# A change to a kernel

A Trainium2 kernel in raw Bass. Each change is traced through the code before it is run; then its result is given, and at the end why.

## The inputs

From the reference program:

~~~python
D_MODEL = 1024
BATCH = 1
SEQ = 256
DEPTH = 1
HEAD_DIM = 64
NSA_HEADS = 8
NSA_GROUPS = 2
NSA_HPG = NSA_HEADS // NSA_GROUPS
CMP_LEN = 32
CMP_STRIDE = 16
CMP_HIDDEN = 256
SEL_BLOCK = 64
SEL_TOPN = 16
WINDOW = 512
SB_HEADS = 8
Q_BLOCK = 128
ROPE_THETA = 10000.0
PEER_HEADS = 8
PEER_NKEYS = 128
PEER_N_EXPERTS = PEER_NKEYS * PEER_NKEYS
PEER_QDIM = 256
PEER_TOPK = 16
PEER_CHUNK = 128
EPS = 1e-6
NEG = -1e30
NSA_W = NSA_HEADS * HEAD_DIM
KV_W = NSA_GROUPS * HEAD_DIM
SB_W = SB_HEADS * HEAD_DIM
IN_WIDTH = NSA_W + 6 * KV_W + 3 * NSA_HEADS + 3 * SB_W + 2 * D_MODEL
kernel_name = "hybrid_nsa_stickbreaking_peer_block"
_drawn_inputs = setup_inputs
def setup_inputs(seed: int = 0) -> dict:
    key = jax.random.key(seed)
    ks = jax.random.split(key, 20)
    f = jnp.float32
    nrm = lambda k, shape, sc: jax.random.normal(k, shape, f) * sc
    L = DEPTH
    return {
        "x": nrm(ks[0], (BATCH, SEQ, D_MODEL), 1.0),
        "norm1_g": 1.0 + nrm(ks[1], (L, D_MODEL), 0.02),
        "w_in": nrm(ks[2], (L, D_MODEL, IN_WIDTH), D_MODEL ** -0.5),
        "q_norm_g": 1.0 + nrm(ks[3], (L, HEAD_DIM), 0.02),
        "k_norm_g": 1.0 + nrm(ks[4], (L, 3, HEAD_DIM), 0.02),
        "cmp_pos_k": nrm(ks[5], (L, CMP_LEN, HEAD_DIM), 0.1),
        "cmp_pos_v": nrm(ks[6], (L, CMP_LEN, HEAD_DIM), 0.1),
        "cmp_k_w1": nrm(ks[7], (L, CMP_LEN * HEAD_DIM, CMP_HIDDEN), (CMP_LEN * HEAD_DIM) ** -0.5),
        "cmp_k_w2": nrm(ks[8], (L, CMP_HIDDEN, HEAD_DIM), CMP_HIDDEN ** -0.5),
        "cmp_v_w1": nrm(ks[9], (L, CMP_LEN * HEAD_DIM, CMP_HIDDEN), (CMP_LEN * HEAD_DIM) ** -0.5),
        "cmp_v_w2": nrm(ks[10], (L, CMP_HIDDEN, HEAD_DIM), CMP_HIDDEN ** -0.5),
        "w_branch_nsa": nrm(ks[11], (L, NSA_W, D_MODEL), NSA_W ** -0.5),
        "w_branch_sb": nrm(ks[12], (L, SB_W, D_MODEL), SB_W ** -0.5),
        "w_out": nrm(ks[13], (L, D_MODEL, D_MODEL), D_MODEL ** -0.5),
        "norm2_g": 1.0 + nrm(ks[14], (L, D_MODEL), 0.02),
        "peer_w_query": nrm(ks[15], (L, D_MODEL, PEER_HEADS * PEER_QDIM), D_MODEL ** -0.5),
        "peer_subkeys": nrm(ks[16], (L, 2, PEER_NKEYS, PEER_QDIM // 2), (PEER_QDIM // 2) ** -0.5),
        "peer_u": nrm(ks[17], (L, PEER_N_EXPERTS, D_MODEL), D_MODEL ** -0.5),
        "peer_v": nrm(ks[18], (L, PEER_N_EXPERTS, D_MODEL), 0.5),
    }
def setup_inputs(seed=0):
    import zlib
    import numpy as np
    out = dict(_drawn_inputs(seed))
    spreads = {}
    factors = {'q_norm_g': 4.612, 'k_norm_g': 5.526, 'cmp_pos_k': 2.995}
    for name, (base, spread) in spreads.items():
        noise = np.random.default_rng([zlib.crc32(name.encode()), seed]).standard_normal(out[name].shape)
        drawn = base * np.exp(spread * noise) if base else spread * noise
        out[name] = __import__('jax').numpy.asarray(drawn.astype(out[name].dtype))
    for name, factor in factors.items():
        out[name] = (out[name] * factor).astype(out[name].dtype)
    return out
~~~

## The kernel

This version passes the check below. Parts that the changes do not touch are left out, as marked.

~~~python
from contextlib import ExitStack
import numpy as np
import concourse.bass as bass
from concourse import mybir
F32 = mybir.dt.float32
F32R = mybir.dt.float32r
U32 = mybir.dt.uint32
ALU = mybir.AluOpType
ACT = mybir.ActivationFunctionType
AXX = mybir.AxisListType.X
P = 128
D = 1024
T = 256
TB = T // P
KT = D // P
# ... lines 16 to 34 left out
T_WQ = 62
N_PRE = 78
N_ALL = N_PRE + 2 * NBLK
RING = 4
SPLIT = 3
UNROLL = 12
WARM = 3
ROUTER = 62
NGRP = T // 4
HALF = NBLK // 2
EARLY = 7
TILES_KEYS, TILES_PAIRS = 14, 25
TILES_NUMBERS = ROUTER - 2 - TILES_KEYS - TILES_PAIRS
PARAMS = dict(g2=8, qg=64, kgc=64, kgs=128, posk=16, posv=16, w2k=128, w2v=128, subk=256, gw=192)
CONSTS = dict(cos=128, sin=128, cosc=64, sinc=64, tri=128, ones=128, mask=384 + 2 * NC_, msb=384, hasc=1, fold=32)
KEPT = dict(ident=128, iota=128, iota16=16, g1=8)
def offsets(table):
    out, at = {}, 0
    for k, n in table.items():
        out[k] = (at, n)
        at += n
    return out, at
PAR, NPAR = offsets(PARAMS)
CST, NCST = offsets(CONSTS)
KEP, NKEP = offsets(KEPT)
def build(nc, x_d, wpre_d, u_d, v_d, par_d, cst_d, kep_d, out_d):
    with ExitStack() as ctx:
        def sb(name, shape, dt=F32):
            return ctx.enter_context(nc.sbuf_tensor(name, shape, dt))
# ... lines 64 to 70 stand in the diff
        lo = sb("lo", [P, SPLIT, 1024], F32R)
        xhi = sb("xhi", [P, 8, T], F32R)
        xlo = sb("xlo", [P, 8, T], F32R)
        auxh = sb("auxh", [P, SPLIT * T], F32R)
        auxl = sb("auxl", [P, SPLIT * T], F32R)
        kep = sb("kep", [P, NKEP])
        eT = sb("eT", [P, 3, T])
        gw2 = sb("gw2", [P, T, 2], F32R)
        same = sb("same", [P, 2, 4, HALF])
        oneA = sb("oneA", [P, 2, 4, 2, HALF], F32R)
        gsum = sb("gsum", [P, HALF, 4])
        oneB = sb("oneB", [P, 2, 4, P], F32R)
        flatA, flatB = (oneA[:, :, :, :, :].rearrange("p q t r k -> p (q t r k)"),
                        oneB[:, :, :, :].rearrange("p q t k -> p (q t k)"))
        flatG = gw2[:, :, :].rearrange("p t r -> p (t r)")
        ohi = [flat[:, z * T:(z + 1) * T] for flat, n in ((flatB, 4), (auxh, 3), (flatG, 1)) for z in range(n)]
# ... lines 87 to 95 stand in the diff
        def carve(n, start=None):
            if start is not None:
                at[0] = start
            a = at[0]
            at[0] += n
            assert at[0] <= NBLK * T
            return big[:, a:a + n]
        h = carve(TB * D).rearrange("p (b d) -> p b d", b=TB)
        par = carve(NPAR)
        cst = carve(NCST)
        def pv(k):
            a, n = PAR[k]
            return par[:, a:a + n]
        def cv_(k):
            a, n = CST[k]
            return cst[:, a:a + n]
        ident = kep[:, KEP["ident"][0]:KEP["ident"][0] + P]
        iota = kep[:, KEP["iota"][0]:KEP["iota"][0] + P]
        iota16 = kep[:, KEP["iota16"][0]:KEP["iota16"][0] + 16]
        g1 = kep[:, KEP["g1"][0]:KEP["g1"][0] + 8]
        xs = carve(TB * D).rearrange("p (b d) -> p b d", b=TB)
        st = carve(64)
        eps = carve(1)
        gcq, gsq = (carve(128).rearrange("p (b d) -> p b d", b=2) for _ in range(2))
        gck, gsk = (carve(256).rearrange("p (b s d) -> p b s d", b=2, s=2) for _ in range(2))
        gcc, gsc = carve(64), carve(64)
# ... lines 122 to 157 left out
        qst = cst[:, 0:1024].rearrange("p (q c) -> p q c", q=2)
        w1 = carve(8 * 1024, start=24576).rearrange("p (n c) -> p n c", n=8)
        sc = carve(4096, start=23040)
# ... lines 161 to 179 left out
        hi_done = sem("hi_done")
        lo_done = sem("lo_done")
        tile_used = sem("tile_used")
# ... lines 183 to 185 left out
        def S(name):
            if name not in N:
                N[name] = sem(name)
            return N[name]
        def is_split(n):
            return n not in T_W1
        def splits(n):
            return n - sum(w < n for w in T_W1)
        def slot(n):
            return splits(n) % SPLIT
        def slot_user(n):
            m = n - 1
            while not is_split(m) or splits(m) > splits(n) - SPLIT:
# ... lines 199 to 220 left out
        def _(sp):
# ... lines 222 to 225 left out
            def load(slot, src):
                sp.dma_start(raw[:, slot, :], src).then_inc(loaded[slot], 16)
# ... lines 228 to 234 left out
            for n in range(RING, T_QSB + RING):
                if is_split(n):
                    sp.wait_ge(lo_done, splits(n) - RING + 1)
                    load(splits(n) % RING, wpre_d[n])
                for z in w1_between.get(n, ()):
                    sp.dma_start(w1[:, z, :], wpre_d[T_W1[z]]).then_inc(w1_in[z], 16)
            def stream(src, first, at_, count):
                def one(i, j):
                    sp.wait_ge(lo_done, i * UNROLL + splits(first + at_ + j - RING + 1))
                    load(splits(first + at_ + j) % RING,
# ... lines 245 to 247 left out
            stream(wpre_d, 0, begin, T_WQ + 8 - begin)
# ... lines 249 to 251 left out
            stream(wpre_d, 0, T_WQ + 8, N_PRE - T_WQ - 8)
# ... lines 253 to 255 left out
            sp.wait_ge(tile_used, N_PRE + NBLK + T // 32)
# ... lines 257 to 262 left out
            sp.wait_ge(S("stored"), 16 * len(out_parts_v))
        @block.tensor
        def _(pe):
            def need(n):
                pe.wait_ge(hi_done, splits(n + 1))
                pe.wait_ge(lo_done, splits(n + 1))
            def tposed(n, out, x_ready=None):
                need(n)
                s = slot(n)
                for k in range(KT):
                    if x_ready is not None:
                        pe.wait_ge(S("xlo_ready"), x_ready + k + 1)
                    xh, xl = (xhi[:, k, :], xlo[:, k, :]) if n < T_WQ else (xqh[k], xql[k])
                    wh, wl = hi[:, s, k * P:(k + 1) * P], lo[:, s, k * P:(k + 1) * P]
                    pe.matmul(out, wh, xh, start=(k == 0), stop=False)
                    pe.matmul(out, wh, xl, start=False, stop=False)
                    m = pe.matmul(out, wl, xh, start=False, stop=(k == KT - 1))
                m.then_inc(tile_used, 1)
            def tposed_low_last(n, out):
                s = slot(n)
                pe.wait_ge(hi_done, splits(n + 1))
                xx = [(xhi[:, k, :], xlo[:, k, :]) if n < T_WQ else (xqh[k], xql[k]) for k in range(KT)]
                for k, (xh, xl) in enumerate(xx):
                    wh = hi[:, s, k * P:(k + 1) * P]
                    pe.matmul(out, wh, xh, start=(k == 0), stop=False)
                    pe.matmul(out, wh, xl, start=False, stop=False)
# ... lines 289 to 294 stand in the diff
                s = slot(n)
                for b in range(TB):
                    for kk in range(2):
                        k = 2 * i + kk
                        wh, wl = hi[:, s, kk * 512:kk * 512 + 512], lo[:, s, kk * 512:kk * 512 + 512]
                        xh, xl = xhi[:, k, b * P:(b + 1) * P], xlo[:, k, b * P:(b + 1) * P]
                        pe.matmul(outs[b], xh, wh, start=(k == 0), stop=False)
                        pe.matmul(outs[b], xh, wl, start=False, stop=False)
                        m = pe.matmul(outs[b], xl, wh, start=False, stop=(k == KT - 1))
                m.then_inc(tile_used, 1)
            def transpose_x():
                for b in range(TB):
                    pe.wait_ge(S("xs_ready"), b + 1)
                    for k in range(KT):
                        m = pe.matmul(bank[4 + k // 2][:, (k % 2) * T + b * P:(k % 2) * T + (b + 1) * P],
                                      h[:, b, k * P:(k + 1) * P], xs[:, b, 0:P], start=True, stop=True)
                        if b and k % 2:
                            m.then_inc(S("xT_ready"), 1)
            def transpose_h():
                for k in range(KT):
                    if k % 4 == 0:
                        pe.wait_ge(S("h_sum"), TB * (k // 4 + 1))
                    for b in range(TB):
                        m = pe.transpose(bank[4 + k // 2][:, (k % 2) * T + b * P:(k % 2) * T + (b + 1) * P],
                                         h[:, b, k * P:(k + 1) * P], ident)
                    if k % 2:
# ... lines 321 to 331 left out
            tposed(T_KC, bank[0][:, 0:T], x_ready=0)
            tposed_low_last(T_VC, bank[3][:, 0:T])
            def compress(w, i):
# ... lines 335 to 344 left out
                m.then_inc(tile_used, 1)
            def gate_logits():
                pe.wait_ge(S("gw_split"), 1)
                out = bank[2][0:24, 0:T]
                for k in range(KT):
                    wh, wl = gwh[:, 24 * k:24 * k + 24], gwl[:, 24 * k:24 * k + 24]
                    pe.matmul(out, wh, xhi[:, k, :], start=(k == 0), stop=False)
                    pe.matmul(out, wh, xlo[:, k, :], start=False, stop=False)
                    m = pe.matmul(out, wl, xhi[:, k, :], start=False, stop=(k == KT - 1))
# ... lines 354 to 370 left out
            def qksb_tile(j):
                tposed(T_QSB + j, bank[(0, 3)[j // 2 % 2]][:, j % 2 * T:(j % 2 + 1) * T])
# ... lines 373 to 423 left out
            def scores(p, br):
# ... lines 425 to 432 left out
                for c0, q_, w_ in ((0, slice(0, P), P), (P, slice(P, T), T)):
                    for i, r in enumerate(rows):
                        m = pe.matmul(bank[4 + i][:, c0:c0 + w_], qT[r, p, q_], kT[r, 2 * br + g, 0:w_],
# ... lines 436 to 442 left out
            def sticks(p):
                if p == 0:
                    pe.wait_ge(S("qksb_out"), 4)
                else:
                    pe.wait_ge(S("x_ready"), p)
# ... lines 448 to 452 left out
            def gate_tile(g):
# ... lines 454 to 457 left out
                tposed(T_GATE + g, bank[0][:, 0:T])
# ... lines 459 to 532 left out
            def branch(i):
# ... lines 534 to 539 left out
                s = slot(n)
                for br in range(2):
# ... lines 542 to 544 left out
                    for k in range(4):
                        c0 = (br * 4 + k) * P
                        wh, wl = hi[:, s, c0:c0 + P], lo[:, s, c0:c0 + P]
                        pe.matmul(out, wh, ohi[4 * br + k], start=(k == 0), stop=False)
                        pe.matmul(out, wh, olo[4 * br + k], start=False, stop=False)
                        m = pe.matmul(out, wl, ohi[4 * br + k], start=False, stop=(k == 3))
                m.then_inc(tile_used, 1)
            branch(0)
            for i in range(8):
# ... lines 554 to 560 left out
                s = slot(n)
                three = []
                for b in range(TB):
                    mh, ml = mixh[:, i % 2, b * P:(b + 1) * P], mixl[:, i % 2, b * P:(b + 1) * P]
                    three.append(((mh, hi), (mh, lo), (ml, hi)))
# ... lines 566 to 569 left out
                                m = pe.matmul(bank[2 * b + f][:, :], a_, w_[:, s, f * 512:(f + 1) * 512],
                                              start=(i == 0 and st_ == 0), stop=False)
                else:
                    for f in range(2):
                        for b in range(TB):
                            for st_, (a_, w_) in enumerate(three[b]):
                                m = pe.matmul(bank[2 * b + f][:, :], a_, w_[:, s, f * 512:(f + 1) * 512],
                                              start=False, stop=(st_ == 2))
                            if 2 * f + b < 3:
                                m.then_inc(S("mixed"), 1)
                m.then_inc(tile_used, 1)
            def key_scores(j):
                pe.wait_ge(S("bank45_read"), j + 1)
                if j >= 2:
                    pe.wait_ge(S("sc_out"), j - 1)
                for p_ in range(2):
                    for b in range(TB):
                        c0 = p_ * T + b * P
                        m = pe.matmul(bank[6 + j % 2][:, c0:c0 + P], qst[:, j % 2, c0:c0 + P],
                                      pv("subk")[:, p_ * P:(p_ + 1) * P], start=True, stop=True)
                m.then_inc(S("key_scores"), 1)
            pe.wait_ge(S("mrg_read"), 8)
            transpose_h()
            for i in range(NH):
                if i >= 2:
                    pe.wait_ge(S("bank45_read"), i - 1)
# ... lines 596 to 606 stand in the diff
                    key_scores(i - 1)
            V0 = N_PRE + NBLK
            def loop_need(i, n):
                pe.wait_ge(hi_done, i * UNROLL + splits(n + 1))
                pe.wait_ge(lo_done, i * UNROLL + splits(n + 1))
            def u_tile(i, j, base):
                n, pair = N_PRE + base + j, (base + j) // 2
                if (base + j) % 2 == 0:
                    pe.wait_ge(S("bank45_read"), i * (UNROLL // 2) + (pair + NH - 2))
                loop_need(i, n)
                s = slot(n)
                out = u_bank[pair % 3][:, ((base + j) % 2) * T:((base + j) % 2 + 1) * T]
                for k in range(KT):
                    wh, wl = hi[:, s, k * P:(k + 1) * P], lo[:, s, k * P:(k + 1) * P]
                    pe.matmul(out, wh, xhi[:, k, :], start=(k == 0), stop=False)
                    pe.matmul(out, wh, xlo[:, k, :], start=False, stop=False)
                    m = pe.matmul(out, wl, xhi[:, k, :], start=False, stop=(k == KT - 1))
                m.then_inc(tile_used, 1)
            def g_group(i, j, base):
                g = base + j
                pe.wait_ge(S("oneA_ready"), i * UNROLL + (g + 1))
                pe.wait_ge(S("oneB_ready"), i * UNROLL + (g + 1))
                pe.wait_ge(S("bank67_read"), i * UNROLL + (g + 1))
                for t in range(4):
                    m = pe.matmul(bank[6 + g % 2][:, 2 * t * HALF:2 * (t + 1) * HALF], oneB[:, g % 2, t, :],
                                  oneA[:, g % 2, t, :, :], start=True, stop=True)
                m.then_inc(S("g_ready"), 1)
            pe.wait_ge(S("bank45_read"), NH - 1)
            pe.wait_ge(S("xn_lo"), KT)
            u_tile(0, 0, 0)
            key_scores(NH - 1)
# ... lines 638 to 654 left out
            def v_tile(i, j, base, first=False, parts=None):
                n = V0 + base + j
                s, z = slot(n), n % SPLIT
# ... lines 658 to 660 left out
                for b in range(TB):
# ... lines 662 to 664 left out
                    wh, wl = auxh[:, c0:c0 + P], auxl[:, c0:c0 + P]
                    three = ((wh, hi), (wh, lo), (wl, hi))
                    for st_, (a_, w_) in enumerate(three):
                        for f in range(2):
                            m = pe.matmul(bank[2 * b + f][:, :], a_, w_[:, s, f * 512:(f + 1) * 512],
                                          start=(first and st_ == 0), stop=False, skip_group_check=True)
                m.then_inc(tile_used, 1)
            def last_two():
                for b, c, w in out_parts_v:
                    for j in (NBLK - 2, NBLK - 1):
                        n = V0 + j
                        s, z = slot(n), n % SPLIT
# ... lines 677 to 680 left out
                        wh, wl = auxh[:, c0:c0 + P], auxl[:, c0:c0 + P]
                        for st_, (a_, w_) in enumerate(((wh, hi), (wh, lo), (wl, hi))):
                            m = pe.matmul(bank[2 * b + c // 512][:, c % 512:c % 512 + w], a_, w_[:, s, c:c + w],
                                          start=False, stop=(j == NBLK - 1 and st_ == 2), skip_group_check=True)
# ... lines 685 to 694 left out
        def _(act):
# ... lines 696 to 700 left out
            def split_hi(n):
                act.wait_ge(loaded[splits(n) % RING], 16 * (splits(n) // RING + 1))
                if n >= SPLIT:
                    act.wait_ge(tile_used, slot_user(n) + 1)
                act.activation(hi[:, slot(n), :], raw[:, splits(n) % RING, :], ACT.Copy).then_inc(hi_done, 1)
# ... lines 706 to 711 left out
            def x_hi(k, which):
                act.wait_ge(S("xT_ready"), (which * KT + k) // 2 + 1)
                act.activation(xhi[:, k, :] if which == 0 else xqh[k], bank[4 + k // 2][:, (k % 2) * T:(k % 2 + 1) * T],
                               ACT.Copy, scale=(g1 if which == 0 else pv("g2"))[:, k:k + 1]).then_inc(S("xhi_ready"), 1)
            def xn_hi(k):
                act.wait_ge(S("xn"), k + 1)
                act.activation(xhi[:, k, :], xn[:, k % 2, :], ACT.Copy).then_inc(S("xn_hi"), 1)
# ... lines 719 to 739 left out
            for k in range(KT):
# ... lines 741 to 743 left out
            act.activation(gwh, pv("gw"), ACT.Copy).then_inc(S("gw_hi"), 1)
            for n in (2, 3, 4, 5, 10, 11):
                split_hi(n)
            act.wait_ge(tile_used, T_KV[3] + 1)
# ... lines 748 to 750 left out
            for b in range(TB):
                m = act.activation(vsw[:, b, :], bank[6 + b][:, T:512], ACT.Copy)
            m.then_inc(S("vsw"), 1)
            def hidden_parts(w):
                act.wait_ge(tile_used, T_W1[4 * w + 3] + 1)
                act.activation(hparts[:, w, :], bank[1 + w][:, 0:CH], ACT.Copy).then_inc(S("hid_parts"), 1)
# ... lines 757 to 764 left out
            act.wait_ge(tile_used, T_Q[3] + 1)
# ... lines 766 to 779 left out
            def qksb_out(i):
                act.wait_ge(tile_used, T_QSB + 2 * i + 2)
                dst = (qsbT if i < 2 else ksbT)[:, 2 * (i % 2):2 * (i % 2) + 2, :]
                act.activation(dst, bank[(0, 3)[i % 2]][:, :].rearrange("p (a t) -> p a t", a=2), ACT.Copy,
# ... lines 784 to 787 left out
            act.activation(ghid.rearrange("p (z c) -> p z c", z=4),
                           bank[1][:, CH:CH + P].rearrange("p (z c) -> p z c", z=4)[:, :, 0:30],
                           ACT.Copy).then_inc(S("ghid"), 1)
# ... lines 791 to 794 left out
            act.activation(vcs[0:NC_, :], bank[1][0:NC_, 2 * P:3 * P], ACT.Copy).then_inc(S("vc_out"), 1)
# ... lines 796 to 801 left out
            for s in range(2):
                act.activation(kT[:, 2 * s:2 * s + 2, :], bank[6 + s][:, :].rearrange("p (a t) -> p a t", a=2),
                               ACT.Copy).then_inc(S("qkT_out"), 1)
            act.wait_ge(S("qT_ready"), 1)
            for s in range(2):
                act.activation(qT[:, 2 * s:2 * s + 2, :], bank[4 + s][:, :].rearrange("p (a t) -> p a t", a=2),
                               ACT.Copy).then_inc(S("qkT_out"), 1)
# ... lines 809 to 812 left out
            act.activation(kcT[:, :, 0:NC_], bank[0][:, 0:32].rearrange("p (g c) -> p g c", g=2)[:, :, 0:NC_],
                           ACT.Copy).then_inc(S("kcT_out"), 1)
# ... lines 815 to 824 left out
            def gate_exp(g):
                act.wait_ge(tile_used, T_GATE + g + 1)
# ... lines 827 to 835 left out
            def pT_out(p, i):
# ... lines 837 to 839 left out
                for br in range(2):
                    act.activation(pT[i][:, 384 * br:384 * (br + 1)], bank[6 + br][:, 0:384],
                                   ACT.Copy).then_inc(S("pT_out"), 1)
            def osb_out(p):
                act.wait_ge(S("osb"), p + 1)
                act.activation(oT.rearrange("p (k a) t -> p k a t", k=2)[:, :, p, :],
                               bank[3][:, :].rearrange("p (k t) -> p k t", k=2), ACT.Copy).then_inc(S("osb_out"), 1)
# ... lines 847 to 850 left out
            for p in range(4):
# ... lines 852 to 858 left out
                act.wait_ge(S("x_ready"), p + 1)
# ... lines 860 to 869 left out
            act.wait_ge(S("osb_out"), NH // 2)
            for a, n, high, _ in out_parts:
                act.activation(high.rearrange("p (a t) -> p a t", a=n), oT[:, a:a + n, :], ACT.Copy).then_inc(S("oT_hi"), 1)
            split_hi(T_GATE + 2 * NH + 2)
            gate_exp(2 * NH - 1)
            def gate_sigmoid(i):
                two = gates.rearrange("p (r a) t -> p r a t", r=2)[:, :, i, :]
                if i == 0:
                    act.wait_ge(S("gate_exp"), 16)
                link(act.activation(two, two, ACT.Ln, bias=1.0))
                act.activation(two, two, ACT.Exp, scale=-1.0).then_inc(S("gate_sig"), 1)
            gate_sigmoid(0)
            for i in range(8):
                act.wait_ge(S("merged"), i + 1)
                if i >= 2:
                    act.wait_ge(tile_used, out_tile(i - 2) + 1)
                act.activation(mixh[:, i % 2, :], mrg[:, i % 2, 512:768],
                               ACT.Copy).then_inc(S("mrg_hi"), 1)
                for n in mix_splits(i)[:2]:
                    split_hi(n)
                if i + 1 < 8:
                    gate_sigmoid(i + 1)
            for k in range(KT):
                x_hi(k, 1)
            split_hi(mix_splits(7)[2])
            for b in range(TB):
# ... lines 896 to 914 stand in the diff
                act.wait_ge(tile_used, i * UNROLL + (n - SPLIT + 1))
                act.activation(hi[:, slot(n), :], raw[:, splits(n) % RING, :], ACT.Copy).then_inc(hi_done, 1)
            def gelu_pair(i, j, base):
                if (base + j) % 2:
                    act.wait_ge(tile_used, i * UNROLL + (N_PRE + base + j + 1))
                    act.activation(big[:, bass.ds(i * (UNROLL * T) + (base + j - 1) * T, 2 * T)],
                                   u_bank[(base + j) // 2 % 3][:, :], ACT.Gelu_apprx_tanh).then_inc(S("bank45_read"), 1)
            def squares_b(i, j, base):
                g = base + j
                if g >= 2:
                    act.wait_ge(S("g_ready"), i * UNROLL + (g - 1))
                for t in range(4):
                    i2 = eT[:, 1, bass.ds(i * (4 * UNROLL) + (4 * (g % NGRP) + t), 1)]
                    m = act.activation(oneB[:, g % 2, t, :], iota, ACT.Square, bias=i2, scale=-1.0)
                m.then_inc(S("dist_sq"), 1)
            def relu_b(i, j, base):
                g = base + j
                act.wait_ge(S("dist_sq"), i * UNROLL + (g + 1))
                act.activation(oneB[:, g % 2, :, :], oneB[:, g % 2, :, :].bitcast(F32), ACT.Relu, bias=1.0,
                               scale=-1.0).then_inc(S("oneB_ready"), 1)
            def w_hi(i, b):
                s = (V0 + b) % SPLIT
                act.activation(auxh[:, s * T:(s + 1) * T], big[:, bass.ds(i * (UNROLL * T) + b * T, T)],
                               ACT.Copy).then_inc(S("whi_done"), 1)
            def w_hi_tokens(b, tb, done):
                c0 = (V0 + b) % SPLIT * T + tb * P
                act.activation(auxh[:, c0:c0 + P], big[:, b * T + tb * P:b * T + (tb + 1) * P],
                               ACT.Copy).then_inc(S(done), 1)
# ... lines 943 to 963 left out
            act.activation(gw2[:, :, 0], eT[:, 2, :], ACT.Copy).then_inc(S("gw2_hi"), 1)
# ... lines 965 to 1007 left out
        def _(dve):
# ... lines 1009 to 1013 left out
            def split_lo(n):
                dve.wait_ge(hi_done, splits(n + 1))
                dve.tensor_tensor(lo[:, slot(n), :], raw[:, splits(n) % RING, :], hi[:, slot(n), :].bitcast(F32),
                                  ALU.subtract).then_inc(lo_done, 1)
            def sharpen(v, y, t):
                link(dve.tensor_tensor(t, y, y, ALU.mult))
                link(dve.tensor_tensor(t, t, v, ALU.mult))
                link(dve.tensor_scalar(t, t, -0.5, 1.5, ALU.mult, ALU.add))
                link(dve.tensor_tensor(y, y, t, ALU.mult))
            def var(ssq, v, y, n):
                link(dve.tensor_scalar(v, ssq, 1.0 / n, EPS, ALU.mult, ALU.add))
                dve.tensor_copy(y, v).then_inc(S("var"), 1)
            def norm_block(b):
                ssq, v, y, t = (st[:, c + b:c + b + 1] for c in (0, 2, 8, 4))
                if b == 0:
                    dve.wait_ge(S("sq_half"), 1)
                    dve.tensor_scalar(st[:, 12:13], st[:, 6:7], 1.0 / D, EPS, ALU.mult, ALU.add).then_inc(S("part"), 1)
                    dve.wait_ge(S("sq_half"), 2)
                    dve.wait_ge(S("part"), 1)
                    dve.tensor_scalar(v, st[:, 7:8], 1.0 / D, st[:, 12:13], ALU.mult, ALU.add).then_inc(S("var0"), 1)
                else:
                    dve.wait_ge(S("sq"), 1)
                    dve.tensor_scalar(v, ssq, 1.0 / D, EPS, ALU.mult, ALU.add).then_inc(S("var0"), 1)
# ... lines 1037 to 1039 left out
                link(dve.tensor_scalar(t, t, -0.5, 1.5, ALU.mult, ALU.add))
                if b == 0:
                    dve.wait_ge(kep_in, 16)
                dve.tensor_scalar(xs[:, b, 0:P], ident, y, t, ALU.mult, ALU.mult).then_inc(S("xs_ready"), 1)
            def norm_x():
                dve.wait_ge(S("sq"), 3)
                dve.wait_ge(S("xlo_ready"), KT)
# ... lines 1047 to 1052 left out
            def x_lo(k, which):
                dve.wait_ge(S("xhi_ready"), which * KT + 2 * (k // 2) + 2)
                xh, xl = (xhi[:, k, :], xlo[:, k, :]) if which == 0 else (xqh[k], xql[k])
                dve.scalar_tensor_tensor(xl, bank[4 + k // 2][:, (k % 2) * T:(k % 2 + 1) * T],
                                         (g1 if which == 0 else pv("g2"))[:, k:k + 1],
                                         xh.bitcast(F32), ALU.mult, ALU.subtract).then_inc(S("xlo_ready"), 1)
# ... lines 1059 to 1063 left out
            for k in range(KT):
# ... lines 1065 to 1069 left out
            def windows(w):
                dve.wait_ge(tile_used, w + 1)
                pos = pv("posk" if w == 0 else "posv")
                for g in range(NG):
                    for l2 in range(2):
# ... lines 1075 to 1077 left out
                        m = dve.tensor_tensor(tok[r, w, :, g, :], win,
                                              pos[r, :].unsqueeze(2).broadcast_to([HD, 16, NC_]), ALU.add)
# ... lines 1080 to 1105 left out
            def rotate(p_, n, a_, b_, src, y, gc, gs, outs, done):
                nh = src.shape[1]
                yb = y.unsqueeze(2).broadcast_to([p_, nh, HD])
# ... lines 1109 to 1112 left out
                for k, o in enumerate(outs):
                    m = dve.tensor_tensor(o, a_, b_, ALU.add)
# ... lines 1115 to 1120 left out
            def per_slot(tab, p_, rep):
                return tab.unsqueeze(2).broadcast_to([p_, tab.shape[1], rep, HD])
            def gate_values():
                dve.wait_ge(S("gnT_ready"), 1)
                link(dve.tensor_scalar(gsig.rearrange("p (b c) -> p b c", b=2),
                                       bank[3][:, 0:64].rearrange("p (b c) -> p b c", b=2)[:, :, 0:24], 1.0, None, ALU.add))
# ... lines 1127 to 1133 left out
            link(dve.tensor_reduce(st[:, 48:56], heads(nrm_a, 8), AXX, ALU.add))
# ... lines 1135 to 1138 left out
            for b in range(TB):
# ... lines 1140 to 1142 left out
                for s in range(2):
                    gc = gck[:, b, s, :].unsqueeze(1).broadcast_to([P, 2, HD])
                    gs = gsk[:, b, s, :].unsqueeze(1).broadcast_to([P, 2, HD])
                    two = slice(2 * s, 2 * s + 2)
                    dve.tensor_tensor(a_[:, two, :], n[:, two, :], gc, ALU.mult)
                    dve.tensor_tensor(b_[:, two, 0:32], n[:, two, 32:64], gs[:, :, 0:32], ALU.mult)
                    m = dve.tensor_tensor(b_[:, two, 32:64], n[:, two, 0:32], gs[:, :, 32:64], ALU.mult)
                link(m)
                for d_ in range(2):
                    m = dve.tensor_tensor(krdup[:, b, :, d_ * HD:(d_ + 1) * HD], a_, b_, ALU.add)
# ... lines 1153 to 1162 left out
            dve.tensor_reduce(st[:, 48:56], heads(nrm_a, 8), AXX, ALU.add)
            link(dve.tensor_reduce(st[:, 56:64], heads(nrm_q, 8), AXX, ALU.add))
# ... lines 1165 to 1180 left out
            link(dve.tensor_reduce(st[0:NC_, 26:28], heads(nrm_c[0:NC_, :], 2), AXX, ALU.add))
# ... lines 1182 to 1194 left out
            def mask_scores(p, br):
# ... lines 1196 to 1200 left out
                for i in range(2):
                    m = dve.tensor_tensor(sm[q][:, i, 414 * br:414 * br + w_], bank[4 + i][:, 0:w_],
                                          cv_("mask")[:, 0:w_], ALU.add)
# ... lines 1204 to 1214 left out
            def stick_logs(p):
# ... lines 1216 to 1218 left out
                for i in range(2):
                    z_ = z_bank[i][:, 0:384]
                    dve.scalar_tensor_tensor(stick_x[:, i, :], z_, 0.0, stick_p[:, i, :], ALU.max, ALU.add)
# ... lines 1222 to 1238 left out
            dve.wait_ge(tile_used, T_VSB + 4)
# ... lines 1240 to 1248 left out
            for p in range(4):
# ... lines 1250 to 1260 left out
                for i in range(2):
                    m = dve.tensor_tensor(stick_x[:, i, :], stick_m[:, i, :], z_bank[i][:, 0:384], ALU.add)
                m.then_inc(S("x_ready"), 1)
# ... lines 1264 to 1278 left out
            for i in range(8):
                q = i % 2
                dve.wait_ge(S("gate_sig"), i + 1)
                dve.wait_ge(tile_used, branch_tile(i) + 1)
# ... lines 1283 to 1288 left out
                dve.wait_ge(S("mrg_read"), i + 1)
                dve.tensor_tensor(mrg[:, q, 512:768], mrg[:, q, 0:T], mrg[:, q, T:512], ALU.add).then_inc(S("merged"), 1)
                dve.wait_ge(S("mrg_hi"), i + 1)
                dve.tensor_tensor(mixl[:, q, :], mrg[:, q, 512:768],
                                  mixh[:, q, :].bitcast(F32), ALU.subtract).then_inc(S("mrg_split"), 1)
                for n in mix_splits(i)[:1 if i == 7 else 2]:
                    split_lo(n)
            for f in range(2):
                for b in range(TB):
                    if 2 * f + b < 3:
                        dve.wait_ge(S("mixed"), 2 * f + b + 1)
                    else:
                        dve.wait_ge(tile_used, T_WQ)
                    c = slice(f * 512, (f + 1) * 512)
                    dve.tensor_tensor(h[:, b, c], h[:, b, c], bank[2 * b + f][:, :], ALU.add).then_inc(S("h_sum"), 1)
            for k in range(KT):
                x_lo(k, 1)
            split_lo(mix_splits(7)[1])
            split_lo(mix_splits(7)[2])
            norm_x()
            dve.tensor_copy(rs2, st[:, 8:10])
            def sc_out(j):
                dve.wait_ge(S("key_scores"), j + 1)
                dst = sc.rearrange("p (b h s k) -> p h s b k", b=2, h=8, s=2)[:, j]
                dve.tensor_copy(dst, bank[6 + j % 2][:, :].rearrange("p (s b k) -> p s b k", s=2, b=2)).then_inc(S("sc_out"), 1)
            def query_splits():
# ... lines 1315 to 1322 stand in the diff
            def loop_lo(i, n):
                dve.wait_ge(hi_done, i * UNROLL + splits(n + 1))
                dve.tensor_tensor(lo[:, slot(n), :], raw[:, splits(n) % RING, :], hi[:, slot(n), :].bitcast(F32),
                                  ALU.subtract).then_inc(lo_done, 1)
            def chains(ops):
                first = own[0]
                for k, op in enumerate(ops):
                    if k >= 2:
                        dve.wait_ge(dve_step, first + k - 1)
                    own[0] += 1
                    op().then_inc(dve_step, 1)
                dve.wait_ge(dve_step, own[0])
            def top16(pair, w_):
                ops = [lambda c=c, s_=s_, v_=v_: dve.max(v_[:, 0:8], s_) for c, (s_, v_) in enumerate(pair)]
                ops += [lambda c=c, s_=s_, v_=v_: dve.max_index(sti[c][:, 0:8], v_[:, 0:8], s_)
                        for c, (s_, v_) in enumerate(pair)]
                ops += [lambda c=c, s_=s_, v_=v_: dve.match_replace(stg2[c][:, 0:w_], v_[:, 0:8], s_, -3e38)
                        for c, (s_, v_) in enumerate(pair)]
                ops += [lambda c=c, v_=v_: dve.max(v_[:, 8:16], stg2[c][:, 0:w_]) for c, (s_, v_) in enumerate(pair)]
                ops += [lambda c=c, v_=v_: dve.max_index(sti[c][:, 8:16], v_[:, 8:16], stg2[c][:, 0:w_])
                        for c, (s_, v_) in enumerate(pair)]
                return ops
            nxt_tile = [0]
            def spread(upto):
                while nxt_tile[0] < upto:
                    loop_lo(0, N_PRE + nxt_tile[0] + SPLIT)
                    nxt_tile[0] += 1
            def choose_keys(c):
                k2 = [slice((2 * c + p_) * 16, (2 * c + p_ + 1) * 16) for p_ in range(2)]
                ops = top16([(sc[:, (2 * c + p_) * P:(2 * c + p_ + 1) * P], tkv[:, k2[p_]]) for p_ in range(2)], P)
                ops += [lambda p_=p_: dve.tensor_copy(tki[:, k2[p_]], sti[p_]) for p_ in range(2)]
                chains(ops)
# ... lines 1355 to 1361 stand in the diff
                    dve.wait_ge(S("sc_out"), NH)
                choose_keys(c)
                if z == 0:
                    sc_out(NH - 1)
                spread(tiles_by_choice[z])
            for c in range(0, 16, 2):
                cc = (c, c + 1)
                c16 = [slice(z * 16, z * 16 + 16) for z in cc]
                dve.wait_ge(S("pair_sums"), c + 2)
                chains(top16([(stg[cc[x] % 4], cval[:, c16[x]]) for x in range(2)], 256))
                spread(TILES_KEYS + (TILES_PAIRS * (c + 1)) // 16)
                for x in range(2):
                    dve.tensor_scalar(sta[x], sti[x], 4, None, ALU.logical_shift_right).then_inc(S("pairs_chosen"), 1)
                    m = dve.tensor_scalar(stb[x], sti[x], 15, None, ALU.bitwise_and)
                link(m)
                for x in range(2):
                    dve.tensor_copy(caf[:, c16[x]], sta[x])
                    m = dve.tensor_copy(cbf[:, c16[x]], stb[x])
                link(m)
                spread(TILES_KEYS + (TILES_PAIRS * (c + 2)) // 16)
            places = iota16.unsqueeze(1).broadcast_to([P, 16, 16])
            eq = [[z.rearrange("p (k a) -> p k a", k=16) for z in two] for two in eqt]
            def sum_picked(c):
                dve.wait_ge(S("picked"), 2 * (c + 1))
                for side, dst in enumerate((i1f, i2f)):
                    dve.tensor_reduce(dst[:, c * 16:c * 16 + 16], eq[c % 2][side], AXX, ALU.add).then_inc(S("key_numbers"), 1)
            for c in range(16):
# ... lines 1389 to 1394 left out
                spread(TILES_KEYS + TILES_PAIRS + (TILES_NUMBERS * (c + 1)) // 16)
# ... lines 1396 to 1403 left out
            link(dve.tensor_reduce(smx[:, 0:16], g3, AXX, ALU.add))
# ... lines 1405 to 1418 left out
            def rows_a(i, j, base):
# ... lines 1420 to 1422 left out
                w_ = gw2[:, bass.ds(i * (4 * UNROLL) + 4 * (g % NGRP), 4), :].bitcast(F32)
                dve.tensor_tensor(oneA[:, g % 2, :, :, :], eq_, w_.unsqueeze(3).broadcast_to([P, 4, 2, HALF]),
                                  ALU.mult).then_inc(S("oneA_ready"), 1)
            def add_parts(i, j, base):
# ... lines 1427 to 1430 left out
                dve.tensor_reduce(gsum[:, :, :], parts, AXX, ALU.add).then_inc(S("bank67_read"), 1)
# ... lines 1432 to 1443 left out
            link(dve.tensor_tensor(gw2[:, :, 1], eT[:, 2, :], gw2[:, :, 0].bitcast(F32), ALU.subtract))
# ... lines 1445 to 1451 left out
            dve.wait_ge(S("bank45_read"), NH + HALF // 2)
# ... lines 1453 to 1470 left out
            dve.wait_ge(S("bank45_read"), NH + NBLK // 2)
# ... lines 1472 to 1484 left out
            for z, (b, c, w) in enumerate(out_parts_v):
                dve.wait_ge(S("sum_ready"), z + 1)
                dve.tensor_tensor(h[:, b, c:c + w], h[:, b, c:c + w], bank[2 * b + c // 512][:, c % 512:c % 512 + w],
                                  ALU.add).then_inc(S("out_ready"), 1)
        @block.gpsimd
        def _(pool):
# ... lines 1491 to 1505 left out
            for k in range(KT):
                if k >= 2:
                    pool.wait_ge(S("xn_lo"), k - 1)
                pool.tensor_tensor(xn[:, k % 2, :], xqh[k].bitcast(F32), xql[k].bitcast(F32), ALU.add).then_inc(S("xn_sum"), 1)
# ... lines 1510 to 1513 left out
            xn_lo(KT - 1)
            pool.wait_ge(S("keys_chosen"), 1)
            for c in range(16):
# ... lines 1517 to 1520 left out
                pool.tensor_tensor(stg[c % 4].rearrange("p (a b) -> p a b", a=16), s1, s2,
                                   ALU.add).then_inc(S("pair_sums"), 1)
# ... lines 1523 to 1530 left out
            def w_lo(i, b):
                s = (V0 + b) % SPLIT
                pool.wait_ge(S("whi_done"), i * UNROLL + (b + 1))
                pool.tensor_tensor(auxl[:, s * T:(s + 1) * T], big[:, bass.ds(i * (UNROLL * T) + b * T, T)],
                                   auxh[:, s * T:(s + 1) * T].bitcast(F32), ALU.subtract).then_inc(S("wlo_done"), 1)
            def w_lo_tokens(b, tb, ready, count, done):
                pool.wait_ge(S(ready), count)
                c0 = (V0 + b) % SPLIT * T + tb * P
                pool.tensor_tensor(auxl[:, c0:c0 + P], big[:, b * T + tb * P:b * T + (tb + 1) * P],
                                   auxh[:, c0:c0 + P].bitcast(F32), ALU.subtract).then_inc(S(done), 1)
# ... lines 1541 to 1552 left out
def lay_out(a):
# ... lines 1554 to 1562 left out
    def stationary(w):
        return w.reshape(KT, P, -1, P).transpose(2, 1, 0, 3).reshape(-1, P, 1024)
# ... lines 1565 to 1583 left out
    u = a["peer_u"][0].reshape(NBLK, P, KT, P).transpose(0, 3, 2, 1).reshape(NBLK, P, 1024)
# ... lines 1585 to 1589 left out
    put("g2", a["norm2_g"][0].reshape(KT, P).T)
# ... lines 1591 to 1598 left out
    put("gw", col["gn"].reshape(KT, P, 24).transpose(1, 0, 2).reshape(P, 192))
# ... lines 1600 to 1633 left out
def kernel(**inputs):
# ... lines 1635 to 1639 left out
    kep[:, KEP["g1"][0]:KEP["g1"][0] + 8] = a["norm1_g"][0].reshape(KT, P).T
# ... lines 1641 to 1647 left out
~~~

## The check

Each version is built for the chip and then run in the instruction-level simulator with its race detector on. The run must end, and the outputs must be finite and agree with the reference within bounds. A version can fail by a data race, a semaphore race, a deadlock, NaN or inf, wrong values, a read of memory that it has not written, or a refusal by the build. The simulator fills memory that was never written with NaN and refuses most reads of bytes that still belong to an earlier tile.

## Change 1, to the kernel above

~~~diff
--- before.py
+++ after.py
@@ -64,7 +64,8 @@
         def sem(name):
             return ctx.enter_context(nc.semaphore(name))
         bank = [ctx.enter_context(nc.psum_tensor(f"bank{i}", [P, 512], F32)) for i in range(8)]
-        u_bank = (bank[4], bank[5], bank[3])
+        u_bank = (bank[5], bank[3], bank[4])
+        q_bank = ((bank[4], bank[5]), (bank[1], bank[2]))
         big = sb("big", [P, NBLK * T])
         raw = sb("raw", [P, RING, 1024])
         hi = sb("hi", [P, SPLIT, 1024], F32R)
@@ -87,9 +88,10 @@
         olo = [flat[:, z * T:(z + 1) * T] for flat, n in ((flatA, 4), (auxl, 3)) for z in range(n)] + [flatG[:, T:2 * T]]
         out_parts = ((0, 4, flatB, flatA), (4, 3, auxh[:, :], auxl[:, :]), (7, 1, flatG[:, 0:T], flatG[:, T:2 * T]))
         mixh, mixl = xhi[:, 0:2, :], xlo[:, 0:2, :]
-        pieces = [flat[:, z * T:(z + 1) * T] for flat, n in (
-            (flatB, 4), (flatA, 4), (auxh, 3), (auxl, 3), (gw2[:, :, :].rearrange("p t r -> p (t r)"), 2)) for z in range(n)]
-        xqh, xql = pieces[:KT], pieces[KT:]
+        xq = [flat[:, 2 * z * T:2 * (z + 1) * T] for flat, n in ((flatB, 2), (flatA, 2), (auxh, 1), (auxl, 1), (flatG, 1))
+              for z in range(n)]
+        xqh = [two[:, 0:T] for two in xq] + [auxh[:, 2 * T:3 * T]]
+        xql = [two[:, T:2 * T] for two in xq] + [auxl[:, 2 * T:3 * T]]
         gwh, gwl = (gw2[:, :, :].rearrange("p t r -> p (t r)")[:, z * 192:(z + 1) * 192] for z in range(2))
         out_parts_v = ((0, 0, 512), (0, 512, 512), (1, 0, 512), (1, 512, 512))
         at = [0]
@@ -289,6 +291,28 @@
                 pe.wait_ge(lo_done, splits(n + 1))
                 for k, (xh, _) in enumerate(xx):
                     m = pe.matmul(out, lo[:, s, k * P:(k + 1) * P], xh, start=False, stop=(k == KT - 1))
+                m.then_inc(tile_used, 1)
+            def query_tile(n, out, x_ready=False, low_last=False):
+                s = slot(n)
+                pe.wait_ge(hi_done, splits(n + 1))
+                if not low_last:
+                    pe.wait_ge(lo_done, splits(n + 1))
+                for k in range(KT):
+                    if x_ready:
+                        pe.wait_ge(S("xlo_ready"), KT + k + 1)
+                    wh, wl = hi[:, s, k * P:(k + 1) * P], lo[:, s, k * P:(k + 1) * P]
+                    if k < len(xq):
+                        pe.matmul(out, wh, xq[k], start=(k == 0), stop=False, skip_group_check=True)
+                    else:
+                        pe.matmul(out[:, 0:T], wh, xqh[k], start=False, stop=False, skip_group_check=True)
+                        pe.matmul(out[:, T:2 * T], wh, xql[k], start=False, stop=True, skip_group_check=True)
+                    if not low_last:
+                        m = pe.matmul(out[:, 0:T], wl, xqh[k], start=False, stop=(k == KT - 1), skip_group_check=True)
+                if low_last:
+                    pe.wait_ge(lo_done, splits(n + 1))
+                    for k in range(KT):
+                        m = pe.matmul(out[:, 0:T], lo[:, s, k * P:(k + 1) * P], xqh[k], start=False,
+                                      stop=(k == KT - 1), skip_group_check=True)
                 m.then_inc(tile_used, 1)
             def normal(n, i, outs):
                 need(n)
@@ -596,11 +620,7 @@
                 if i == 0:
                     pe.wait_ge(S("xlo_ready"), KT + 2)
                 for p_ in range(2):
-                    out = bank[4 + i % 2][:, p_ * T:(p_ + 1) * T]
-                    if i == 0 and p_ == 1:
-                        tposed_low_last(T_WQ + 1, out)
-                    else:
-                        tposed(T_WQ + 2 * i + p_, out, x_ready=KT if i + p_ == 0 else None)
+                    query_tile(T_WQ + 2 * i + p_, q_bank[i % 2][p_][:, :], x_ready=(i + p_ == 0), low_last=(i == 0 and p_ == 1))
                 if i == 1:
                     rstd_rows()
                 if i >= 1:
@@ -896,19 +916,33 @@
                 act.wait_ge(S("h_sum"), TB + b + 1)
                 squares(b)
             rstd(4, st[:, 8:10])
+            def query_low(i, p_):
+                act.activation(qst[:, i % 2, p_ * T:(p_ + 1) * T], q_bank[i % 2][p_][:, T:2 * T],
+                               ACT.Copy).then_inc(S("q_low"), 1)
+            def sc_out(j):
+                act.wait_ge(S("key_scores"), j + 1)
+                dst = sc.rearrange("p (b h s k) -> p h s b k", b=2, h=8, s=2)[:, j]
+                act.activation(dst, bank[6 + j % 2][:, :].rearrange("p (s b k) -> p s b k", s=2, b=2),
+                               ACT.Copy).then_inc(S("sc_out"), 1)
             for i in range(NH):
                 split_hi(T_WQ + 2 * i + 3)
                 if 2 <= i < 6:
                     xn_hi(2 * i - 4)
+                if i >= 2:
+                    act.wait_ge(S("key_scores"), i - 1)
+                if i != 1:
+                    query_low(i, 0)
                 split_hi(T_WQ + 2 * i + 4)
                 if 2 <= i < 6:
                     xn_hi(2 * i - 3)
                 if i == 1:
                     act.wait_ge(S("rB_ready"), 1)
                     act.activation(rB, bank[0][:, 0:T], ACT.Copy, scale=-1.0).then_inc(S("rB"), 1)
-                if i >= 2:
-                    act.wait_ge(S("key_scores"), i - 1)
-                act.activation(qst[:, i % 2, :], bank[4 + i % 2][:, :], ACT.Copy).then_inc(S("bank45_read"), 1)
+                if i == 1:
+                    query_low(i, 0)
+                query_low(i, 1)
+                if i:
+                    sc_out(i - 1)
             V0 = N_PRE + NBLK
             def loop_hi(i, n):
                 act.wait_ge(loaded[splits(n) % RING], i * (16 * (UNROLL // RING)) + 16 * (splits(n) // RING + 1))
@@ -1315,8 +1349,12 @@
                 for i in range(NH):
                     split_lo(T_WQ + 2 * i + 3)
                     split_lo(T_WQ + 2 * i + 4)
+                    for p_ in range(2):
+                        dve.wait_ge(S("q_low"), 2 * i + p_ + 1)
+                        q_ = qst[:, i % 2, p_ * T:(p_ + 1) * T]
+                        m = dve.tensor_tensor(q_, q_, q_bank[i % 2][p_][:, 0:T], ALU.add)
+                    m.then_inc(S("bank45_read"), 1)
                     if i:
-                        sc_out(i - 1)
                         if i <= EARLY:
                             dve.wait_ge(S("sc_out"), i)
                             choose_keys(i - 1)
@@ -1355,7 +1393,7 @@
             query_splits()
             dve.tensor_copy(smx[:, 0:1], tkv[:, 0:1]).then_inc(S("keys_chosen"), 1)
             rest = (8, 9, 10, 11, 12, 13, 14, 7, 15)
-            tiles_by_choice = (2, 4, 5, 7, 8, 9, 11, 12, TILES_KEYS)
+            tiles_by_choice = (2, 4, 5, 7, 8, 10, 11, 13, TILES_KEYS)
             spread(1)
             for z, c in enumerate(rest):
                 if c == NH - 1:
~~~

### Trace

1. Hunks in order.
   - (a) `u_bank` becomes banks 5, 3, 4; `q_bank` is new: (4,5) for even heads, (1,2) for odd.
   - (b) `pieces` goes. `xq` holds seven 512-column pairs over flatB, flatA, auxh, auxl, flatG; k = 7 uses the last 256 columns of auxh and auxl.
   - (c) PE gains `query_tile`.
   - (d) The head loop calls it, one bank per `p_`.
   - (e) ACT gains `query_low` (semaphore `q_low`) and `sc_out`; its copy of a whole query bank goes.
   - (f) DVE adds the high half into `qst` and increments `bank45_read`; its `sc_out(i - 1)` goes.
   - (g) Two entries of `tiles_by_choice` rise by one.

2. Shapes of `xq`. T = 256. oneB is 2·4·128 = 1024 columns, giving two pairs. NBLK is 128 if a block is 128 experts (u is reshaped to `NBLK, P, KT, P`), so HALF = 64 and oneA is 1024 columns, two pairs. auxh and auxl hold 768, one pair each plus columns 512:768; gw2 holds 512. That makes seven pairs and eight entries in each list. Views are contiguous F32R, 512 moving columns fill one 2 KiB bank, and `flatG` is defined above its use. The bytes covered are those of the old pieces, so later writers of these buffers meet the same last readers: query tiles and the pool's `xn_sum`. Any use of `pieces` in omitted lines cannot be seen.

3. Accumulation. Does the start flag lose a half? For k = 0 one matmul with start writes all 512 columns; by the Trainium skill's PSUM page that clears the bank's bits, then sets those of the written columns. Every later matmul has `start=False` and adds. For k = 1..6 the pair gives wh·xh on the left and wh·xl on the right; k = 7 issues these separately. wl·xh always goes left. With `low_last`, eight wl matmuls follow after `lo_done`. Left plus right is the old three-term sum, and `m` is bound on both paths. No half is lost.

4. First bank writes. Banks 4..7 hold transposed h until `x_lo(k, 1)` reads them. Head 0, p_ = 0 writes bank 4 after `xlo_ready` ≥ KT+2, when k = 0 and 1 are read by both engines (x_lo itself waits on xhi_ready). Inside, k waits for KT+k+1, ending at KT+8, so bank 5 is free when p_ = 1 starts. Banks 1 and 2 held the mixed output; `transpose_h` waited for `h_sum` ≥ 4 at k = 4, which closes head 1. `rstd_rows` is omitted; its printed consumer reads bank 0 only.

5. `query_low` has no wait of its own. Does its tile exist? `split_hi(T_WQ+2i+3)` waits for `tile_used` ≥ slot_user+1. Three split tiles back is T_WQ+2i, so the bound is T_WQ+2i+1: tile p_ = 0 is complete. `split_hi(T_WQ+2i+4)` gives T_WQ+2i+2 for p_ = 1. For i = 0: 63 and 64; i = 4: 71 and 72; i = 7: n = 79 and 80 give 77 and 78. All calls stand after the matching split.

6. Bank conflicts inside a head. DVE waits for `q_low` ≥ 2i+p_+1, so ACT has finished with that bank; ACT's next read is the other bank. PE's return to the pair waits on `bank45_read` ≥ i-1, the count after DVE's add of head i-2. That add followed ACT's reads, so both readers are covered. The add has one PSUM input and one SBUF input, which the PSUM page allows.

7. `qst` reuse and overlaps. At i ≥ 2 ACT waits for `key_scores` ≥ i-1 before writing; this is head i-2's scores, the last reader of that half. `qst[:, 1]` is cst columns 512:1024, and ones stands at 512:640. Could the earlier write destroy ones before `rstd_rows`? At i = 1 both `query_low` calls come after the `rB_ready` wait, through `if i != 1`. Head 0 writes only 0:512, as the old copy did, one tile sooner.

8. Deadlock, middle trip i = 4. PE runs tiles 70 and 71, then key_scores(3), which needs `bank45_read` ≥ 4 (add of head 3) and `sc_out` ≥ 2. ACT splits 73, waits for key_scores ≥ 3 (issued before tile 70), reads bank 4, splits 74, reads bank 5, then waits for key_scores ≥ 4. DVE splits 73 and 74 low, adds, then waits for `sc_out` ≥ 4, which ACT gives next. Nothing PE needs for tiles 70, 71 or key_scores(3) lies behind these waits: hi of 71 came at ACT's i = 3 and its lo at DVE's i = 3. For i = 0 and 1, key_scores(0) follows head 1 and needs add(0) only. At i = 7, ACT's sc_out(6) needs key_scores(6), hence add(6) and `sc_out` ≥ 5. No cycle appears.

9. Two engines now increment `sc_out`. ACT gives 1..7, DVE the eighth. DVE waits for `sc_out` ≥ 7 at i = 7, before its own sc_out(7); ordered. `bank45_read` has DVE for 1..8, then ACT's gelu. Can gelu come before the eighth? The first gelu needs u tile 1, which PE issues after key_scores(7), waiting for `bank45_read` ≥ 8. Ordered as well.

10. The u banks. Pair 0 writes bank 5 after ≥ 7: head 6 used (4,5) and is read, head 7 is in (1,2). Pair 1 takes bank 3, and pair 2 takes bank 4 after ≥ 8. Pair 3 returns to bank 5 at ≥ 9, gelu of pair 0. UNROLL/2 = 6 is a multiple of 3, so dynamic trips keep the rotation. Bank 3's last pair is 61 where it was 62; the V waits are partly omitted, but the bank is released earlier.

11. `sc` on ACT. The destination for j is [128, 2, 2, 128], matching the source view; ACT may read PSUM and write SBUF. Bank 6+j%2 is rewritten only after `sc_out` ≥ j-1. Older DVE accesses to these columns precede add(0), then PE, then ACT's wait. Choices 0..6, then 8..14, read heads that ACT wrote before the seventh count; 7 and 15 follow DVE's own copy and its wait for 8.

12. `tiles_by_choice` stays monotone and ends at 14, so the same splits merely come earlier within the choices; each waits on hi_done, and ACT's printed u-tile work needs none of the later choices.

13. Weighing. No fault was met. The riskiest access is ACT's unguarded-looking read of a query bank in `query_low(i, 0)`; the wait `act.wait_ge(tile_used, slot_user(n) + 1)` in the preceding `split_hi` closes it. What remains uncertain is `rstd_rows` and other omitted users of banks 1 to 5. The forecast is a pass.

Verdict before the run: it passes the check (chance of passing: 84 in 100).

### Result

The version passed the check. It also gave the right result on a Trainium2 chip.

## Why change 1 passed

A near version failed with a data race:

~~~text
RaceCondition: Single-core race (core 0)
WRITE(big) without proper synchronization with prior op READ(big) which is PE instruction #1458, but this WRITE is only synchronized with PE instructions through #1440.
Prior Instruction I-2373 :  PE Matmult wait:S[xs_ready]>=3 out=[dt.float32@bank0_set:[[512, 128], [1, 128]]] in=[dt.float32@big_set+4519:[[32768, 128], [1, 128]], dt.float32@big_set+3560:[[32768, 128], [1, 128]]] start_tensor_calc=True stop_tensor_calc=True tile_size=(128, 128) tile_position=(0, 0) 
[cut]
~~~

From that version to this one:

~~~diff
--- before.py
+++ after.py
@@ -931,5 +931,6 @@
                 if i >= 2:
                     act.wait_ge(S("key_scores"), i - 1)
-                query_low(i, 0)
+                if i != 1:
+                    query_low(i, 0)
                 split_hi(T_WQ + 2 * i + 4)
                 if 2 <= i < 6:
@@ -938,4 +939,6 @@
                     act.wait_ge(S("rB_ready"), 1)
                     act.activation(rB, bank[0][:, 0:T], ACT.Copy, scale=-1.0).then_inc(S("rB"), 1)
+                if i == 1:
+                    query_low(i, 0)
                 query_low(i, 1)
                 if i:
~~~

The easiest place to break is `qst[:, 1]`, which is `cst` columns 512:1024. CONSTS puts `ones` at 512:640, so head 1's first half, 512:768, lands on it, and `rstd_rows()` still reads it after both head 1 query tiles. The last wait on PE ahead of the early call, in `split_hi(T_WQ + 2 * i + 3)`, gives `tile_used` ≥ 65: tile 64 alone. The lines that keep it right are `if i != 1:` and the second `query_low(i, 0)` placed behind `act.wait_ge(S("rB_ready"), 1)`.

The near version called `query_low(i, 0)` early for every head. Its message fits. With h at 2048 columns and NPAR = 1000, `cst` starts at 3048, so `big_set+3560` is `ones`; NCST = 1471 puts `xs` at 4519, the other operand. The read is the Matmult into bank 0, which `rB` is copied from. The part shown does not name the writer, but between the two versions only `query_low(1, 0)` moves. The numbers fit it: #1458 is 18 after #1440, which is tile 65's 17 matmuls and then this read.

The deciding rule comes from the code (the overlap) and the message: a write on one engine needs a wait covering the last reader on another engine.

The trace in hindsight. The forecast was right. Step 7 decided it: it asked whether the earlier write could destroy `ones` before `rstd_rows` and closed this with `if i != 1` and the `rB_ready` wait; the near version had the wait but called `query_low(1, 0)` ahead of it. The recount agrees: `tile_used` bounds 63, 64, 71, 72, 77 and 78; `sc_out` ≥ 4 at head 4 and ≥ 7 at head 7; last bank 3 pair 61. Step 13 ranked the `slot_user` wait as the riskiest closure; that wait holds, but alone it would not protect head 1.

Step 9's order of u tile 1 after `key_scores(NH - 1)` and step 7's `rB_ready` increment rest on left-out lines. The passing run settles for the checker the doubts over `rstd_rows` and other users of banks 1 to 5; the correct chip result is one run.

To carry over. When a copy into an overlaid buffer is split and its first half moved earlier, list what else lives in that half's columns, and check that the wait still ahead of it covers the last reader, on each trip separately.
